# A change to a kernel

A Trainium2 kernel in Tile. Each change is traced through the code before it is run; then its result is given, and at the end why.

## The inputs

From the reference program:

~~~python
D_MODEL = 1024
BATCH = 1
SEQ = 2048
DEPTH = 1
HEAD_DIM = 64
N_HEADS_A = 8
N_KV_A = 2
N_HEADS_B = 8
N_KV_B = 2
WIDTH_A = N_HEADS_A * HEAD_DIM
WIDTH_B = N_HEADS_B * HEAD_DIM
MIX_WIDTH = WIDTH_A + WIDTH_B
Q_BLOCK = 128
WINDOW = 128
GRID_W = 64
ROPE_THETA = 10000.0
EPS = 1e-6
D_FF = ((8 * D_MODEL + 3 * 256 - 1) // (3 * 256)) * 256
IN_COLS = (N_HEADS_A + 2 * N_KV_A + N_HEADS_B + 2 * N_KV_B) * HEAD_DIM
SPLITS = tuple(int(s) for s in np.cumsum([WIDTH_A, N_KV_A * HEAD_DIM, N_KV_A * HEAD_DIM,
                                           WIDTH_B, N_KV_B * HEAD_DIM])[:])
kernel_name = "hybrid_axial_global_windowed_sink_gqa_encoder"
_drawn_inputs = setup_inputs
def setup_inputs(seed: int = 0) -> dict:
    key = jax.random.key(seed)
    ks = jax.random.split(key, 16)
    f32 = jnp.float32
    def gain(k, n):
        return 1.0 + 0.05 * jax.random.normal(k, (DEPTH, n), f32)
    def dense(k, fan_in, fan_out):
        return jax.random.normal(k, (DEPTH, fan_in, fan_out), f32) * fan_in ** -0.5
    return {
        "x": jax.random.normal(ks[0], (BATCH, SEQ, D_MODEL), f32),
        "norm_mix_pre": gain(ks[1], D_MODEL),
        "w_in": dense(ks[2], D_MODEL, IN_COLS),
        "q_norm_a": gain(ks[3], HEAD_DIM),
        "k_norm_a": gain(ks[4], HEAD_DIM),
        "sink_b": 0.5 * jax.random.normal(ks[5], (DEPTH, N_HEADS_B), f32),
        "group_norm_a": gain(ks[6], WIDTH_A),
        "group_norm_b": gain(ks[7], WIDTH_B),
        "w_out": dense(ks[8], MIX_WIDTH, D_MODEL),
        "norm_mix_post": gain(ks[9], D_MODEL),
        "norm_ffn_pre": gain(ks[10], D_MODEL),
        "w_gate": dense(ks[11], D_MODEL, D_FF),
        "w_up": dense(ks[12], D_MODEL, D_FF),
        "w_down": dense(ks[13], D_FF, D_MODEL),
        "norm_ffn_post": gain(ks[14], D_MODEL),
    }
def setup_inputs(seed=0):
    import zlib
    import numpy as np
    out = dict(_drawn_inputs(seed))
    spreads = {}
    factors = {'sink_b': 8.0}
    for name, (base, spread) in spreads.items():
        noise = np.random.default_rng([zlib.crc32(name.encode()), seed]).standard_normal(out[name].shape)
        drawn = base * np.exp(spread * noise) if base else spread * noise
        out[name] = __import__('jax').numpy.asarray(drawn.astype(out[name].dtype))
    for name, factor in factors.items():
        out[name] = (out[name] * factor).astype(out[name].dtype)
    return out
~~~

## The kernel

This version passes the check below. Parts that the changes do not touch are left out, as marked.

~~~python
from contextlib import ExitStack
import numpy as np
import concourse.bass as bass
import concourse.tile as tile
from concourse import mybir
from concourse.masks import make_identity
from concourse._compat import with_exitstack
F32 = mybir.dt.float32
F32R = mybir.dt.float32r
AF = mybir.ActivationFunctionType
ALU = mybir.AluOpType
AX = mybir.AxisListType
PSUM = bass.MemoryType.PSUM
DRAM = bass.MemoryType.DRAM
P = 128
S = 2048
D = 1024
NT = S // P
NK = D // P
HD = 64
DFF = 2816
NFF = DFF // P
CH = 512
NCH = S // CH
TPC = CH // P
EPS = 1e-6
SAFE_SCORE = 40.0
AHEAD = 3
LATE = 2
HP = 0
GAP = 400
# ... lines 32 to 37 stand in the diff
    return ap.bitcast(F32R)
ROWS = (slice(0, HD), slice(HD, P))
def mix(*streams):
    live = [[0.0, total, gen] for total, gen in streams]
    while live:
        s = min(live, key=lambda e: e[0] / e[1])
        try:
            s[0] += next(s[2])
        except StopIteration:
            live.remove(s)
def chain(*gens):
    for g in gens:
        yield from g
class Layer:
    def __init__(self, ctx, tc, ins, out):
# ... lines 53 to 55 left out
        nc = self.nc
        dram = ctx.enter_context(tc.tile_pool(name="dram", bufs=1, space=DRAM))
        def scratch(name, shape, n):
            return [dram.tile(shape, F32, name=f"{name}{i}") for i in range(n)]
        self.QA = scratch("QA", [P, 2, 512], NT)
        self.K1D = scratch("K1D", [4, P, 2, P], NT // 4)
        self.K2D = scratch("K2D", [4, HD + 1, 2, P], NT // 4)
        self.VD = scratch("VD", [4, P, 2, 192], NT // 4)
        self.OB = scratch("OB", [P, 512], NT)
# ... lines 65 to 70 stand in the diff
        make_identity(nc, self.ident)
        self.z1 = cp.tile([P, P], F32R, name="z1")
        nc.vector.memset(f32(self.z1)[:, 0:HD], 0.0)
        nc.vector.memset(f32(self.z1)[:, HD:P], 1.0)
        self.ones2 = cp.tile([P, 2], F32, name="ones2")
        nc.vector.memset(self.ones2, 1.0)
        self.mhalf = cp.tile([P, 16], F32, name="mhalf")
        nc.vector.memset(self.mhalf, -0.5)
        self.sink_b = cp.tile([P, 8], F32, name="sink_b")
        self.sink_c = cp.tile([8, 1], F32, name="sink_c")
# ... lines 81 to 86 stand in the diff
        p = c.enter_context(self.tc.tile_pool(name=name, bufs=bufs, side=side, reuse_waits="tile", **kw))
        return p, c.close
    def load(self, dst, src):
        self.nc.sync.dma_start(out=dst, in_=src)
    def bcast_row(self, dst, src):
        self.load(dst, src.partition_broadcast(P))
    def rsqrt(self, out, ssq, n, w):
        nc = self.nc
        ms = self.sm.tile([P, 16], F32, tag="ms", name="ms")
        nc.vector.tensor_scalar(ms[:, :w], ssq, 1.0 / n, EPS, op0=ALU.mult, op1=ALU.add)
        nc.gpsimd.tensor_tensor(out, ms[:, :w], self.mhalf[:, :w], op=ALU.pow)
    def bank(self, pool, tag, bufs=1):
        return pool.tile([P, 512], F32, tag=tag, bufs=bufs, name=tag)
    def mm_bank(self):
        return self.bank(self.ps, "mm", 3)
    def run(self):
        nc, tc = self.nc, self.tc
        self.ps, close_ps = self.pool("ps", psum=True)
        self.bp, close_b = self.pool("bp", 2)
        ps_p, close_pp = self.pool("ps_p", psum=True, side="right")
        self.ps_p = ps_p
        self.wp, close_w = self.pool("wp", 2, side="right")
        self.load(self.gpre, self.i["norm_mix_pre"].rearrange("(k p) -> p k", p=P))
# ... lines 110 to 115 left out
        self.load_w_in(2, NK)
        for g in (self.prep(0), self.prep(1)):
            for _ in g:
                pass
        mix((2 * 15552, self.proj((0, 1))), (24000, self.wait(20000, self.prep(2))))
        for t in range(2, NT):
# ... lines 122 to 128 left out
            b += [self.prep(t + 1)] if t + 1 < NT else []
            b += [self.bmax(t - 2)]
            mix((15552, self.proj((t,))), (10500, chain(*b)))
        for _ in chain(self.battn(NT - 3), self.heads(NT - 1)):
            pass
        close_w()
        close_pp()
        self.ap, close_a = self.pool("ap", 2, side="right")
        self.ps_a, close_pa = self.pool("ps_a", psum=True, side="right")
        self.load_kv()
        reg = nc.values_load(self.flag[0:1, 0:1], min_val=0, max_val=1)
        with tc.If(reg > 0):
            self.shifts()
        self.load_shift(0)
        tail = chain(self.bmax(NT - 2), self.battn(NT - 2), self.bmax(NT - 1), self.battn(NT - 1))
        self.stream = self.attn()
        self.unit = 0
        mix((18000, tail), (36000, self.take(32 + LAG)))
# ... lines 147 to 167 stand in the diff
    def small_consts(self):
        nc = self.nc
        gains = self.sm.tile([1, 2, HD], F32, tag="gains", bufs=1, name="gains")
        big = self.sm.tile([1, 4], F32, tag="big", bufs=1, name="big")
        for j, nm in enumerate(("q_norm_a", "k_norm_a")):
            self.load(gains[:, j], self.i[nm].rearrange("(o d) -> o d", o=1))
        nc.vector.tensor_tensor(gains, gains, gains, op=ALU.mult)
        nc.vector.tensor_reduce(big[:, 0:2], gains, axis=AX.X, op=ALU.max)
# ... lines 176 to 181 stand in the diff
            for h in range(2):
                self.load(self.gg[ROWS[h], 4 * j:4 * j + 4],
                          self.i[nm][256 * h:256 * h + 256].rearrange("(p d) -> d p", d=HD))
    def b_consts(self):
        nc, bp = self.nc, self.bp
        self.G = self.wp.tile([P, 2, 2, HD], F32, tag="G", bufs=1, name="G")
        for j, nm in enumerate(("q_norm_a", "k_norm_a")):
            self.bcast_row(self.G[:, j, 0, :], self.i[nm])
            self.bcast_row(self.G[:, j, 1, 0:32], self.i[nm][32:64])
            self.bcast_row(self.G[:, j, 1, 32:64], self.i[nm][0:32])
        nc.vector.tensor_scalar(self.G[:, 0], self.G[:, 0], 0.125, None, op0=ALU.mult)
        self.band = bp.tile([P, 3 * P], F32, tag="band", bufs=1, name="band")
        nc.gpsimd.memset(self.band, 0.0)
        for cs, sg in ((slice(0, P), 1), (slice(2 * P, 3 * P), -1)):
            nc.gpsimd.affine_select(out=self.band[:, cs], in_=self.band[:, cs], pattern=[[sg, P]],
# ... lines 197 to 199 left out
        for t in range(NT):
            self.load(self.SH[t], zero)
# ... lines 202 to 214 left out
    def load_w_in(self, k0, k1):
        nc, wp = self.nc, self.wp
        w_in = self.i["w_in"].rearrange("(k p) n -> p k n", p=P)
        if k0 == 0:
            self.w_hi = wp.tile([P, NK, 1536], F32R, tag="w_hi", bufs=1, name="w_hi")
            self.w_lo = wp.tile([P, NK, 1536], F32R, tag="w_lo", bufs=1, name="w_lo")
        for k in range(k0, k1):
            for n in range(3):
                raw = self.bp.tile([P, 512], F32, tag=("pf", "ph", "pl")[n], bufs=2, name="wraw")
                if n < 2:
                    self.load(raw, w_in[:, k, 768 * n:768 * n + 512])
                    outs = [[w[:, k, n * 512:(n + 1) * 512].rearrange("p (q g d) -> p g q d", g=2, d=HD)[:, g]
                             for g in range(2)] for w in (self.w_hi, self.w_lo)]
                    srcs = [raw[:, g * 256:(g + 1) * 256].rearrange("p (q d) -> p q d", d=HD) for g in range(2)]
                else:
                    self.load(raw.rearrange("p (a c) -> p a c", a=2),
                              w_in[:, k].rearrange("p (a c) -> p a c", a=2)[:, :, 512:768])
                    outs = [[w[:, k, 1024:1536]] for w in (self.w_hi, self.w_lo)]
                    srcs = [raw]
                for src, hi, lo in zip(srcs, *outs):
                    nc.scalar.activation(hi, src, AF.Copy, scale=self.gpre[:, k:k + 1])
                    nc.vector.scalar_tensor_tensor(lo, src, self.gpre[:, k:k + 1], f32(hi),
                                                   op0=ALU.mult, op1=ALU.subtract)
    def load_x(self, t):
        if t < NT and t not in self.xts:
            x_t = self.wp.tile([P, D], F32, tag="x", name="x_t")
            self.load(x_t, self.i["x"][t * P:(t + 1) * P, :])
            self.xts[t] = x_t
    def prep(self, t):
        nc, wp, sm = self.nc, self.wp, self.sm
        self.load_x(t)
        x_t = self.xts[t]
        tab = wp.tile([P, 4, HD], F32, tag="tab", name="tab")
        self.load(tab, self.i["rope"][t * P:(t + 1) * P])
        hl = []
        for h in range(2):
            tp = self.bank(self.ps, "oo", 2) if t == 2 else self.mm_bank()
            for k in range(4):
                nc.tensor.transpose(out=tp[:, k * P:(k + 1) * P],
                                    in_=x_t[:, (h * 4 + k) * P:(h * 4 + k + 1) * P], identity=self.ident)
            xh = wp.tile([P, 4, P], F32R, tag="xh", bufs=4, name="xh")
            xl = wp.tile([P, 4, P], F32R, tag="xl", bufs=4, name="xl")
            tpv = tp.rearrange("p (k c) -> p k c", k=4)
            nc.scalar.activation(xh, tpv, AF.Copy)
            nc.vector.tensor_tensor(xl, tpv, f32(xh), op=ALU.subtract)
            hl.append((xh, xl))
            yield 436
        ssq = sm.tile([P, 1], F32, tag="ssq", name="ssq")
        nc.scalar.activation(x_t, x_t, AF.Square, accum_out=ssq)
        rstd = sm.tile([P, 2], F32, tag="rstd", name="rstd")
        self.rsqrt(rstd[:, 0:1], ssq, D, 1)
        nc.vector.tensor_scalar(rstd[:, 1:2], rstd[:, 0:1], 0.125, None, op0=ALU.mult)
        TA = wp.tile([P, 2, 2, HD], F32, tag="TA", bufs=1, name="TA")
        nc.gpsimd.tensor_tensor(TA, tab[:, 0:2].unsqueeze(1).broadcast_to([P, 2, 2, HD]), self.G, op=ALU.mult)
# ... lines 269 to 288 left out
    def evac(self, t, pq):
# ... lines 290 to 298 left out
        for j, hi, lo in ((0, va[:, :, HD:P], va[:, :, 0:HD]), (1, vb[:, :, 0, 0:HD], vb[:, :, 1, 0:HD])):
            src = kv[:, j, P:2 * P].rearrange("p (g d) -> p g d", g=2)
# ... lines 301 to 308 left out
    def rope(self, t):
        nc, wp, sm = self.nc, self.wp, self.sm
        hl, rstd, tab, TA = self.pre.pop(t)
# ... lines 312 to 314 left out
        sq = wp.tile([P, 640], F32, tag="rs", bufs=1, name="sq")
# ... lines 316 to 320 left out
        nc.vector.tensor_tensor(a3, a3, f.unsqueeze(2).broadcast_to([P, 10, HD]), op=ALU.mult)
        res = []
        for grp in (1, 0):
            src = nat[:, grp, :].rearrange("p (h d) -> p h d", d=HD)
# ... lines 325 to 342 left out
    def heads(self, t):
# ... lines 344 to 348 left out
        for j, src in ((1, rb), (0, ra)):
            nc.tensor.transpose(out=tk[:, j, :], in_=src[:, 8:10, :].rearrange("p h d -> p (h d)"),
                                identity=self.ident)
# ... lines 352 to 371 left out
        for src, R in ((rb, RB), (ra, RA)):
            tp = self.mm_bank()
# ... lines 374 to 385 left out
    def bmax(self, t):
        nc, bp, sm = self.nc, self.bp, self.sm
# ... lines 388 to 392 left out
        lo = 1 if t == 0 else 0
        hi = 2 if t == NT - 1 else 3
# ... lines 395 to 398 left out
        for h in range(8):
# ... lines 400 to 403 left out
            nc.vector.tensor_tensor_reduce(out=sc[:, 0:n], in0=sc[:, 0:n], in1=self.band[:, lo * P:hi * P],
                                           op0=ALU.add, op1=ALU.max, scale=1.0, scalar=-3.0e38,
                                           accum_out=mx[:, h:h + 1])
            yield 163
        nc.vector.tensor_tensor(mx, mx, self.sink_b, op=ALU.max)
        tp = self.mm_bank()
# ... lines 410 to 423 left out
    def battn(self, t):
# ... lines 425 to 431 left out
        for u in range(len(units) + 2):
# ... lines 433 to 450 left out
            if u >= 2:
# ... lines 452 to 456 left out
                V = self.VB[kb % self.NR]
# ... lines 458 to 470 left out
    def load_kv(self):
# ... lines 472 to 474 left out
        self.V = ap.tile([P, NT, 2, 192], F32R, tag="V", bufs=1, name="V")
        self.qt, self.fin = {}, {}
        self.nxy, self.ns = 0, 0
        for q in range(NT // 4):
            ts = slice(4 * q, 4 * q + 4)
# ... lines 480 to 484 left out
    def shifts(self):
        nc, ap, sm = self.nc, self.ap, self.sm
        for t in range(NT):
# ... lines 488 to 500 left out
            tp = self.mm_bank()
# ... lines 502 to 528 left out
        for _ in range(2):
# ... lines 530 to 532 left out
    def take(self, stop):
        while self.unit < stop:
            try:
                with self.tc.high_priority(offset=HP):
                    c = next(self.stream)
            except StopIteration:
                return
            yield c
    def normalize(self, o, den, j):
        cs = slice(j * P, (j + 1) * P)
        self.nc.vector.reciprocal(den[:, cs], den[:, cs])
        self.nc.vector.tensor_tensor(o[:, cs], o[:, cs], den[:, cs], op=ALU.mult)
    def attn(self):
        nc, ap = self.nc, self.ap
        units = [(t, g, kt) for t in range(NT) for g in range(2) for kt in range(NT)]
        pend, acc, XY, out, later, norm = {}, {}, {}, {}, {}, {}
        for u in range(len(units) + AHEAD + LATE + 6):
            self.unit = u
            if u < len(units):
# ... lines 552 to 565 left out
                else:
                    nc.scalar.activation(ph, sc, AF.Copy)
                nc.vector.tensor_tensor(pl, sc, f32(ph), op=ALU.subtract)
                if kt in POOL_KT:
                    a = acc.get((t, g))
                    if a is None:
                        acc[t, g] = ph
                    elif a.dtype == F32R:
                        acc[t, g] = ap.tile([P, 512], F32, tag="acc", name="acc")
                        nc.gpsimd.tensor_tensor(acc[t, g], f32(a), f32(ph), op=ALU.add)
                    else:
                        nc.gpsimd.tensor_tensor(a, a, f32(ph), op=ALU.add)
                pend[u] = ph, pl
                yield 432
            if 0 <= u - AHEAD < len(units):
                t, g, kt = units[u - AHEAD]
                ph, pl = pend.pop(u - AHEAD)
                f, l = kt == 0, kt == NT - 1
                if f:
                    XY[t, g] = self.xy_banks(t)
                X, Y = XY[t, g]
                nc.tensor.matmul(X, lhsT=self.V[:, kt, g, 0:P], rhs=ph, start=f, stop=l)
                nc.tensor.matmul(Y, lhsT=self.V[:, kt, g, HD:192], rhs=pl, start=f, stop=False)
                if kt not in POOL_KT:
                    nc.tensor.matmul(Y, lhsT=self.z1, rhs=ph, start=False, stop=False)
                if l:
                    if g == 0:
                        out[t] = (ap.tile([P, 512], F32, tag="oa", bufs=2, name="oa"),
                                  ap.tile([P, 512], F32, tag="dena", bufs=1, name="dena"))
                    oa = out[t][0]
                    nc.scalar.activation(oa[ROWS[g]], X[HD:P], AF.Copy)
                    nc.vector.tensor_tensor(oa[ROWS[g]], X[0:HD], oa[ROWS[g]], op=ALU.add)
                    later[u + LATE] = t, g
                yield 432
            if u in later:
                t, g = later.pop(u)
                oa, den = out[t]
                X, Y = XY.pop((t, g))
                a = acc.pop((t, g))
                ah = ap.tile([P, 512], F32R, tag="aha", bufs=1, name="aha")
                al = ap.tile([P, 512], F32R, tag="ala", bufs=1, name="ala")
                nc.scalar.activation(ah, a, AF.Copy)
                nc.vector.tensor_tensor(al, a, f32(ah), op=ALU.subtract)
                nc.tensor.matmul(Y, lhsT=self.z1, rhs=ah, start=False, stop=False)
                nc.tensor.matmul(Y, lhsT=self.z1, rhs=al, start=False, stop=True)
                nc.scalar.activation(den[ROWS[g]], Y[HD:P], AF.Copy)
                nc.vector.tensor_tensor(oa[ROWS[g]], Y[0:HD], oa[ROWS[g]], op=ALU.add)
                if g == 1:
                    norm[u + 1] = t, oa, den, 0
                yield 432
            if u in norm:
                t, oa, den, j = norm.pop(u)
                self.normalize(oa, den, j)
                if j < 3:
                    norm[u + 1] = t, oa, den, j + 1
                else:
                    self.fin[t] = oa
    def load_w_out(self):
        nc, op = self.nc, self.op
# ... lines 625 to 631 stand in the diff
            nc.scalar.activation(self.wo_hi[:, j], raw, AF.Copy, scale=self.gg[:, j:j + 1])
            nc.vector.scalar_tensor_tensor(self.wo_lo[:, j], raw, self.gg[:, j:j + 1], f32(self.wo_hi[:, j]),
                                           op0=ALU.mult, op1=ALU.subtract)
    def outproj(self, t):
        nc, op, sm = self.nc, self.op, self.sm
        ob = op.tile([P, 512], F32, tag="ob", bufs=1, name="ob")
        self.load(ob, self.OB[t])
        gs = self.bank(self.ps_a, "ow")
        hl = []
        for j, o in ((1, ob), (0, self.fin.pop(t))):
            h_ = op.tile([P, 512], F32R, tag="oh", name="oh")
            l_ = op.tile([P, 512], F32R, tag="ol", name="ol")
            nc.scalar.activation(h_, o, AF.Copy)
            yield GAP
            nc.vector.tensor_tensor(l_, o, f32(h_), op=ALU.subtract)
            yield GAP
            sq = op.tile([P, 512], F32, tag="sqo", bufs=1, name="sqo")
            nc.scalar.activation(sq, o, AF.Square)
            yield GAP
            rd = op.tile([P, P], F32, tag="rd", bufs=1, name="rd")
            nc.vector.tensor_reduce(rd, sq.rearrange("p (h c) -> p c h", h=4), axis=AX.X, op=ALU.add)
            nc.tensor.matmul(gs[:, 2 * j:2 * j + 2], lhsT=rd, rhs=self.ones2, start=True, stop=True)
            hl.append((h_, l_))
            yield 430
        hl = hl[::-1]
        rg = sm.tile([P, 4], F32, tag="rg", name="rg")
        self.rsqrt(rg, gs[:, 0:4], 512, 4)
        mix_ = op.tile([P, D], F32, tag="mix", bufs=1, name="mix")
        for n in range(2):
            cs = slice(n * 512, (n + 1) * 512)
            for j in range(2):
                h_, l_ = hl[j]
                ps = self.bank(self.ps_a, "ow")
                for p in range(4):
                    pc = slice(p * P, (p + 1) * P)
                    k = 4 * j + p
                    nc.tensor.matmul(ps, lhsT=h_[:, pc], rhs=self.wo_hi[:, k, cs], start=(p == 0), stop=False)
                    yield 216
                    nc.tensor.matmul(ps, lhsT=h_[:, pc], rhs=self.wo_lo[:, k, cs], start=False, stop=False)
                    yield 216
                    nc.tensor.matmul(ps, lhsT=l_[:, pc], rhs=self.wo_hi[:, k, cs], start=False, stop=(p == 3))
                    yield 216
                if j == 0:
                    nc.scalar.activation(mix_[:, cs], ps, AF.Copy, scale=rg[:, 0:1])
                else:
                    nc.vector.scalar_tensor_tensor(mix_[:, cs], ps, rg[:, 2:3], mix_[:, cs],
# ... lines 678 to 822 stand in the diff
_INS = ["x", "norm_mix_pre", "w_in", "q_norm_a", "k_norm_a", "sink_b", "group_norm_a", "group_norm_b", "w_out",
        "norm_mix_post", "norm_ffn_pre", "w_gate", "w_up", "w_down", "norm_ffn_post"]
def rope_tables():
    rows = S // 64
    row = np.repeat(np.arange(rows, dtype=np.float32), 64)
    col = np.tile(np.arange(64, dtype=np.float32), rows)
    fa = (10000.0 ** (-np.arange(16) / 16)).astype(np.float32)
    fb = (10000.0 ** (-np.arange(32) / 32)).astype(np.float32)
    ang_a = np.concatenate([row[:, None] * fa[None], col[:, None] * fa[None]], axis=-1)
    ang_b = np.arange(S, dtype=np.float32)[:, None] * fb[None]
    t = np.empty((S, 4, HD), np.float32)
# ... lines 834 to 838 left out
def kernel(**inputs):
    import concourse.bacc as _bacc
    from concourse.bass_utils import run_bass_kernel_spmd as _run
# ... lines 842 to 850 left out
    out = nc.dram_tensor("out_0_dram", (S, D), F32, kind="ExternalOutput").ap()
# ... lines 852 to 854 left out
    return r.results[0]["out_0_dram"].reshape(1, S, D)
~~~

## The check

Each version is built for the chip and then run in the instruction-level simulator with its race detector on. The run must end, and the outputs must be finite and agree with the reference within bounds. A version can fail by a data race, a semaphore race, a deadlock, NaN or inf, wrong values, a read of memory that it has not written, or a refusal by the build. The simulator fills memory that was never written with NaN and refuses most reads of bytes that still belong to an earlier tile. Tile gives a tile its slot at its first write; tiles of one tag take their slots in the order in which the code first writes them, while other ready work may be reordered; a deadlock over slots is found when the kernel is built.

## Change 1, to the kernel above

~~~diff
--- before.py
+++ after.py
@@ -32,6 +32,13 @@
 LAG = AHEAD + LATE + 7
 POOL_KT = tuple(k for k in range(NT) if k not in (7, 14, 15))
 DVE_HI = ()
+PREP_NS = 500
+GU_ORDER = (1, 6, 2, 7, 5, 4, 3)
+FX_P = (1, 6)
+W_BUFS = 5
+WD_BUFS = 18
+TAIL = 3
+XR = 3
 def f32(ap):
     return ap.bitcast(F32)
 def r32(ap):
@@ -65,6 +72,9 @@
         self.SH = scratch("SH", [8, P], NT)
         self.MX = scratch("MX", [P, D], NT)
         self.X2 = scratch("X2", [P, D], NT)
+        self.XA = [scratch(f"XA{c}_", [P, 2, 4, P], 4) for c in range(2)]
+        self.XB = [scratch(f"XB{c}_", [P, 5, 4, P], 4) for c in range(2)]
+        self.AC = [scratch(f"AC{c}_", [P, 7, CH], NFF // 2) for c in range(2)]
         cp = ctx.enter_context(tc.tile_pool(name="const", bufs=1))
         self.sm = ctx.enter_context(tc.tile_pool(name="small", bufs=3))
         self.ident = cp.tile([P, P], F32, name="ident")
@@ -81,6 +91,7 @@
         self.flag = cp.tile([1, 1], mybir.dt.int32, name="flag")
         self.gg = cp.tile([P, 8], F32, name="gg")
         self.gpre = cp.tile([P, NK], F32, name="gpre")
+        self.gf = cp.tile([P, NK], F32, name="gf")
     def pool(self, name, bufs=1, side="left", psum=False):
         kw = {"space": PSUM} if psum else {}
         c = ExitStack()
@@ -147,21 +158,51 @@
         close_b()
         self.op, close_op = self.pool("op", 2)
         self.load_w_out()
+        self.ffn_consts(self.op)
+        early = {6 + (i * 8) // 8: i for i in range(8)}
         for t in range(1, NT):
-            mix((33000, self.take(32 * t + 32 + LAG)), (11300 + 9 * GAP, self.outproj(t - 1)))
+            side = [self.outproj(t - 1)]
+            if t in early:
+                side.append(self.ffn_prep(early[t], lambda: self.op.tile([P, D], F32, tag="xr", bufs=XR, name="xr"),
+                                          lambda: self.bank(self.ps_a, "ow")))
+            mix((33000, self.take(32 * t + 32 + LAG)), (11300 + 9 * GAP + 8 * PREP_NS * (len(side) - 1), chain(*side)))
         for _ in self.take(1 << 30):
             pass
         close_a()
         close_ps()
-        self.fp, close_f = self.pool("fp", 2, side="right")
+        self.wg = self.i["w_gate"].rearrange("(k p) n -> p k n", p=P)
+        self.wu = self.i["w_up"].rearrange("(k p) n -> p k n", p=P)
+        self.fx, close_fx = self.pool("fx", side="right")
         self.ps_g, close_g = self.pool("ps_g", psum=True)
-        self.ffn_consts()
-        mix((12000, self.outproj(NT - 1)), (12000, self.ffn_prep(0)))
+        self.ngu = 0
+        for _ in self.outproj(NT - 1):
+            pass
         close_op()
         close_pa()
-        self.run_ffn()
+        self.fl, close_fl = self.pool("fl")
+        self.ps_h, close_h = self.pool("ps_h", psum=True, side="right")
+        self.ffn_consts(self.fl)
+        NJ = NFF // 2
+        for c in range(2):
+            X = {}
+            def sweep(c=c, X=X):
+                for j in range(NJ):
+                    yield from self.gate_up(c, j, X, j == 0)
+            if c == 0:
+                prep = chain(*(self.ffn_prep(t, self.st, self.gu_bank) for t in range(8, NT)))
+                mix((NJ * 56 * 648, sweep()), (8 * 9 * PREP_NS, self.wait(3000, prep)))
+            else:
+                for _ in sweep():
+                    pass
+        close_fl()
+        close_fx()
+        self.fd, close_fd = self.pool("fd", side="right")
+        self.gfp = self.fd.tile([P, D], F32, tag="gfp", bufs=1, name="gfp")
+        self.bcast_row(self.gfp, self.i["norm_ffn_post"])
+        self.down()
+        close_fd()
+        close_h()
         close_g()
-        close_f()
     def wait(self, ns, gen):
         yield ns
         yield from gen
@@ -176,6 +217,7 @@
         nc.vector.tensor_tensor(big[:, 2:3], big[:, 0:1], big[:, 1:2], op=ALU.mult)
         nc.vector.tensor_scalar(big[:, 3:4], big[:, 2:3], (SAFE_SCORE / 8.0) ** 2, None, op0=ALU.is_gt)
         nc.vector.tensor_copy(self.flag, big[:, 3:4])
+        self.load(self.gf, self.i["norm_ffn_pre"].rearrange("(k p) -> p k", p=P))
         self.bcast_row(self.sink_b, self.i["sink_b"])
         self.load(self.sink_c, self.i["sink_b"].rearrange("(p o) -> p o", o=1))
         for j, nm in ((0, "group_norm_a"), (1, "group_norm_b")):
@@ -625,7 +667,7 @@
         self.wo_hi = op.tile([P, 8, D], F32R, tag="wo_hi", bufs=1, name="wo_hi")
         self.wo_lo = op.tile([P, 8, D], F32R, tag="wo_lo", bufs=1, name="wo_lo")
         for j in range(8):
-            raw = op.tile([P, D], F32, tag="xr", name="woraw")
+            raw = op.tile([P, D], F32, tag="xr", bufs=XR, name="woraw")
             for h in range(2):
                 r0 = 512 * (j // 4) + 256 * h + HD * (j % 4)
                 self.load(raw[ROWS[h]], self.i["w_out"][r0:r0 + HD])
@@ -678,145 +720,260 @@
                                                    op0=ALU.mult, op1=ALU.add)
                 yield GAP
         self.load(self.MX[t], mix_)
-    def ffn_consts(self):
-        self.gf = self.fp.tile([P, D], F32, tag="gf", bufs=1, name="gf")
-        self.bcast_row(self.gf, self.i["norm_ffn_pre"])
-        self.gpost = self.fp.tile([P, D], F32, tag="gpost", bufs=1, name="gpost")
+    def ffn_consts(self, pool):
+        self.gpost = pool.tile([P, D], F32, tag="gpost", bufs=1, name="gpost")
         self.bcast_row(self.gpost, self.i["norm_mix_post"])
-        self.wg = self.i["w_gate"].rearrange("(k p) n -> p k n", p=P)
-        self.wu = self.i["w_up"].rearrange("(k p) n -> p k n", p=P)
-        self.wd = self.i["w_down"].rearrange("(f p) n -> p f n", p=P)
-    def run_ffn(self):
-        self.fl, close_fl = self.pool("fl", 2)
-        self.ps_d, close_d = self.pool("ps_d", psum=True, side="right")
-        self.gfp = self.fl.tile([P, D], F32, tag="gfp", bufs=1, name="gfp")
-        self.bcast_row(self.gfp, self.i["norm_ffn_post"])
-        for ch in range(NCH):
-            h = self.h
-            a = []
-            for f in range(NFF):
-                a.append(self.gate_up(h, f))
-            stash, sq = {}, {}
-            for n in range(2):
-                acc = self.down(a, n, ch == NCH - 1 and n == 1)
-                self.finish(ch, n, acc, stash, sq)
-                if n == 0 and ch + 1 < NCH:
-                    for _ in self.ffn_prep(ch + 1):
-                        pass
-        close_fl()
-        close_d()
-    def ffn_prep(self, ch):
-        nc, fp, sm = self.nc, self.fp, self.sm
-        hh = fp.tile([P, NK, CH], F32R, tag="hh", bufs=1, name="hh")
-        hl = fp.tile([P, NK, CH], F32R, tag="hl", bufs=1, name="hl")
-        self.h = hh, hl
-        for i in range(TPC):
-            t = ch * TPC + i
-            m_t = fp.tile([P, D], F32, tag="mix", bufs=1, name="mix_t")
-            self.load(m_t, self.MX[t])
-            x_t = fp.tile([P, D], F32, tag="x2", name="x2")
-            self.load(x_t, self.i["x"][t * P:(t + 1) * P, :])
-            s2 = sm.tile([P, 2], F32, tag="s2", name="s2")
-            r2 = sm.tile([P, 2], F32, tag="r2", name="r2")
-            for j in range(2):
-                for n in range(2):
-                    junk = fp.tile([P, 512], F32, tag="silu", name="junkp")
-                    cs = slice(n * 512, (n + 1) * 512)
-                    s1 = sm.tile([P, 2], F32, tag="s1", name="s1") if n == 0 else s1
-                    nc.scalar.activation(junk, (m_t, x_t)[j][:, cs], AF.Square, accum_out=s1[:, n:n + 1])
-                nc.vector.tensor_tensor(s2[:, j:j + 1], s1[:, 0:1], s1[:, 1:2], op=ALU.add)
-                self.rsqrt(r2[:, j:j + 1], s2[:, j:j + 1], D, 1)
-                if j == 0:
-                    nc.vector.scalar_tensor_tensor(m_t, m_t, r2[:, 0:1], self.gpost, op0=ALU.mult, op1=ALU.mult)
-                    nc.vector.tensor_tensor(x_t, x_t, m_t, op=ALU.add)
-                    self.load(self.X2[t], x_t)
-            nc.vector.scalar_tensor_tensor(x_t, x_t, r2[:, 1:2], self.gf, op0=ALU.mult, op1=ALU.mult)
-            for b in range(2):
-                tp = self.bank(self.ps_g, "gu", 4)
+    def ffn_prep(self, t, tile, bank):
+        nc, sm = self.nc, self.sm
+        c, q, late = t // 8, t % 4, t % 8 >= 4
+        m_t = tile()
+        self.load(m_t, self.MX[t])
+        x_t = tile()
+        self.load(x_t, self.i["x"][t * P:(t + 1) * P, :])
+        xt = tile()
+        s2 = sm.tile([P, 2], F32, tag="s2", name="s2")
+        r2 = sm.tile([P, 2], F32, tag="r2", name="r2")
+        nc.scalar.activation(xt, m_t, AF.Square, accum_out=s2[:, 0:1])
+        self.rsqrt(r2[:, 0:1], s2[:, 0:1], D, 1)
+        yield PREP_NS
+        nc.vector.scalar_tensor_tensor(m_t, m_t, r2[:, 0:1], self.gpost, op0=ALU.mult, op1=ALU.mult)
+        yield PREP_NS
+        nc.vector.tensor_tensor(x_t, x_t, m_t, op=ALU.add)
+        self.load(self.X2[t], x_t)
+        yield PREP_NS
+        nc.scalar.activation(xt, x_t, AF.Square, accum_out=s2[:, 1:2])
+        self.rsqrt(r2[:, 1:2], s2[:, 1:2], D, 1)
+        yield PREP_NS
+        nc.vector.tensor_scalar(x_t, x_t, r2[:, 1:2], None, op0=ALU.mult)
+        xv = xt.rearrange("p (s k c) -> p s k c", s=2, k=4)
+        yield PREP_NS
+        for s in range(2):
+            tp = bank()
+            for k in range(4):
+                nc.tensor.transpose(out=tp[:, k * P:(k + 1) * P],
+                                    in_=x_t[:, (4 * s + k) * P:(4 * s + k + 1) * P], identity=self.ident)
+            nc.vector.tensor_tensor(xv[:, s], tp.rearrange("p (k c) -> p k c", k=4),
+                                    self.gf[:, 4 * s:4 * s + 4].unsqueeze(2).broadcast_to([P, 4, P]), op=ALU.mult)
+            yield PREP_NS
+        if not late:
+            self.load(self.XA[c][q], xv)
+            return
+        self.load(self.XB[c][q][:, 0], xv[:, 1])
+        xo = tile()
+        ov = xo.rearrange("p (s k c) -> p s k c", s=2, k=4)
+        self.load(ov, self.XA[c][q])
+        T = nc.gpsimd.tensor_tensor
+        T(ov[:, 0], xv[:, 0], ov[:, 0], op=ALU.subtract)
+        T(xv[:, 0], xv[:, 1], xv[:, 0], op=ALU.subtract)
+        yield PREP_NS
+        T(xv[:, 1], xv[:, 1], ov[:, 0], op=ALU.subtract)
+        T(ov[:, 1], xv[:, 1], ov[:, 1], op=ALU.subtract)
+        self.load(self.XB[c][q][:, 1:3], xv)
+        self.load(self.XB[c][q][:, 3:5], ov)
+        yield PREP_NS
+    X_SRC = {1: (0, 0), 2: (0, 1), 3: (1, 0), 7: (1, 1), 6: (1, 2), 5: (1, 3), 4: (1, 4)}
+    def x_combo(self, c, p):
+        nc = self.nc
+        pool = self.fx if p in FX_P else self.fl
+        xh = pool.tile([P, 4, CH], F32R, tag=f"xh{p}", bufs=1, name=f"xh{p}")
+        xl = pool.tile([P, 4, CH], F32R, tag=f"xl{p}", bufs=1, name=f"xl{p}")
+        b, s = self.X_SRC[p]
+        for h in range(2):
+            st = self.st().rearrange("p (q k c) -> p q k c", q=2, k=4)
+            for q in range(2):
+                self.load(st[:, q], (self.XA, self.XB)[b][c][2 * h + q][:, s])
+            cs = slice(2 * h * P, (2 * h + 2) * P)
+            hi = xh[:, :, cs].rearrange("p k (q c) -> p q k c", q=2)
+            lo = xl[:, :, cs].rearrange("p k (q c) -> p q k c", q=2)
+            for q in range(2):
+                nc.scalar.activation(hi[:, q], st[:, q], AF.Copy)
+                nc.vector.tensor_tensor(lo[:, q], st[:, q], f32(hi[:, q]), op=ALU.subtract)
+        return xh, xl
+    def st(self):
+        return self.fl.tile([P, D], F32, tag="st", bufs=4, name="st")
+    def w_load(self, w, j):
+        nc, fx = self.nc, self.fx
+        raw = fx.tile([P, NK, 2 * P], F32, tag="wraw", bufs=2, name="wraw")
+        self.load(raw, w[:, :, 2 * P * j:2 * P * (j + 1)])
+        A = {(r, s): raw[:, 4 * s:4 * s + 4, r * P:(r + 1) * P] for r in (0, 1) for s in (0, 1)}
+        S = {i: fx.tile([P, 4, P], F32, tag=f"s{i}", bufs=1, name=f"s{i}") for i in range(1, 5)}
+        self.sums(nc.gpsimd, S, A[0, 0], A[0, 1], A[1, 0], A[1, 1])
+        return {1: A[0, 0], 2: A[0, 1], 3: S[4], 4: A[1, 1], 5: S[1], 6: S[2], 7: S[3]}
+    def sums(self, eng, S, a11, a12, a21, a22):
+        eng.tensor_tensor(S[1], a21, a22, op=ALU.add)
+        eng.tensor_tensor(S[2], S[1], a11, op=ALU.subtract)
+        eng.tensor_tensor(S[3], a11, a21, op=ALU.subtract)
+        eng.tensor_tensor(S[4], a12, S[2], op=ALU.subtract)
+    def gate_up(self, c, j, X, fresh):
+        nc, fx = self.nc, self.fx
+        gate = {}
+        for u, w in enumerate((self.wg, self.wu)):
+            ops = self.w_load(w, j)
+            o = {}
+            def sb(name, bufs):
+                return fx.tile([P, CH], F32, tag=f"{name}{u}", bufs=bufs, name=name)
+            def done(key, src):
+                if u == 0:
+                    nc.scalar.activation(o[key], src, AF.Silu)
+                    gate[key] = o[key]
+                else:
+                    eng = nc.vector if key in ("11", "12") else nc.gpsimd
+                    eng.tensor_tensor(gate[key], gate[key], src, op=ALU.mult)
+            for p in GU_ORDER:
+                if fresh and u == 0:
+                    X[p] = self.x_combo(c, p)
+                xh, xl = X[p]
+                wh = fx.tile([P, 4, P], F32R, tag="wh", bufs=W_BUFS, name="wh")
+                wl = fx.tile([P, 4, P], F32R, tag="wl", bufs=W_BUFS, name="wl")
+                nc.scalar.activation(wh, ops[p], AF.Copy)
+                nc.vector.tensor_tensor(wl, ops[p], f32(wh), op=ALU.subtract)
+                ps = self.gu_bank()
                 for k in range(4):
-                    nc.tensor.transpose(out=tp[:, k * P:(k + 1) * P],
-                                        in_=x_t[:, (4 * b + k) * P:(4 * b + k + 1) * P], identity=self.ident)
-                tpv = tp.rearrange("p (k c) -> p k c", k=4)
-                d = hh[:, 4 * b:4 * b + 4, i * P:(i + 1) * P]
-                nc.scalar.activation(d, tpv, AF.Copy)
-                nc.vector.tensor_tensor(hl[:, 4 * b:4 * b + 4, i * P:(i + 1) * P], tpv, f32(d), op=ALU.subtract)
-                yield 436
-    def gate_up(self, h, f):
-        nc, fp, fl = self.nc, self.fp, self.fl
-        hh, hl = h
-        ps = []
-        for w in (self.wg, self.wu):
-            raw = fp.tile([P, NK, P], F32, tag="wraw", bufs=2, name="wraw")
-            self.load(raw, w[:, :, f * P:(f + 1) * P])
-            wh = fp.tile([P, NK, P], F32R, tag="wh", bufs=3, name="wh")
-            wl = fp.tile([P, NK, P], F32R, tag="wl", bufs=3, name="wl")
-            nc.scalar.activation(wh, raw, AF.Copy)
-            nc.vector.tensor_tensor(wl, raw, f32(wh), op=ALU.subtract)
-            o = self.bank(self.ps_g, "gu", 4)
-            for k in range(NK):
-                nc.tensor.matmul(o, lhsT=wh[:, k, :], rhs=hh[:, k, :], start=(k == 0), stop=False)
-                nc.tensor.matmul(o, lhsT=wh[:, k, :], rhs=hl[:, k, :], start=False, stop=False)
-                nc.tensor.matmul(o, lhsT=wl[:, k, :], rhs=hh[:, k, :], start=False, stop=(k == NK - 1))
-            ps.append(o)
-        s = fp.tile([P, 512], F32, tag="silu", name="silu")
-        nc.scalar.activation(s, ps[0], AF.Silu)
-        nc.vector.tensor_tensor(s, ps[1], s, op=ALU.mult)
-        ah = fl.tile([P, 512], F32R, tag="ah", bufs=NFF, name="ah")
-        al = fl.tile([P, 512], F32R, tag="al", bufs=NFF, name="al")
-        nc.scalar.activation(ah, s, AF.Copy)
-        nc.vector.tensor_tensor(al, s, f32(ah), op=ALU.subtract)
+                    nc.tensor.matmul(ps, lhsT=wh[:, k, :], rhs=xh[:, k, :], start=(k == 0), stop=False)
+                    nc.tensor.matmul(ps, lhsT=wh[:, k, :], rhs=xl[:, k, :], start=False, stop=False)
+                    nc.tensor.matmul(ps, lhsT=wl[:, k, :], rhs=xh[:, k, :], start=False, stop=(k == 3))
+                    yield 648
+                if p == 1:
+                    o["11"] = sb("c11", 2 - u)
+                    nc.scalar.activation(o["11"], ps, AF.Copy)
+                elif p == 6:
+                    o["12"] = sb("c12", 2 - u)
+                    nc.vector.tensor_tensor(o["12"], ps, o["11"], op=ALU.add)
+                elif p == 7:
+                    o["21"] = sb("c21", 2 - u)
+                    nc.vector.tensor_tensor(o["21"], ps, o["12"], op=ALU.add)
+                elif p == 5:
+                    o["22"] = sb("c22", 2 - u)
+                    nc.vector.tensor_tensor(o["22"], ps, o["21"], op=ALU.add)
+                    nc.vector.tensor_tensor(o["12"], ps, o["12"], op=ALU.add)
+                    done("22", o["22"])
+                elif p == 4:
+                    nc.vector.tensor_tensor(o["21"], o["21"], ps, op=ALU.subtract)
+                    done("21", o["21"])
+                elif p == 3:
+                    nc.vector.tensor_tensor(o["12"], ps, o["12"], op=ALU.add)
+                    done("12", o["12"])
+                elif p == 2:
+                    nc.vector.tensor_tensor(o["11"], ps, o["11"], op=ALU.add)
+                    done("11", o["11"])
+        S = dict(zip((1, 2, 3, 4), (o["11"], o["12"], o["21"], o["22"])))
+        self.sums(nc.gpsimd, S, gate["11"], gate["21"], gate["12"], gate["22"])
+        for p, src in ((1, gate["11"]), (2, gate["21"]), (3, S[4]), (4, gate["22"]), (5, S[1]), (6, S[2]), (7, S[3])):
+            self.load(self.AC[c][j][:, p - 1], src)
+    def gu_bank(self):
+        self.ngu += 1
+        return self.bank(self.ps_g, "gu", 5) if self.ngu % 8 < 5 else self.bank(self.ps_h, "gv", 3)
+    NJ = NFF // 2
+    B_SRC = {1: (0, 0), 2: (1, 0), 3: (1, 1)}
+    def wd_quarter(self, j, r, n):
+        st = self.fd.tile([P, CH], F32, tag="wdr", bufs=4, name="wdr")
+        f = 2 * j + r
+        self.load(st, self.i["w_down"][f * P:(f + 1) * P, n * CH:(n + 1) * CH])
+        return st
+    def wd_combo(self, p, j):
+        nc, fd = self.nc, self.fd
+        if p in self.B_SRC:
+            src = self.wd_quarter(j, *self.B_SRC[p])
+        elif p == 5:
+            src = self.T[j] = fd.tile([P, CH], F32, tag=f"T{j}", bufs=1, name=f"T{j}")
+            nc.gpsimd.tensor_tensor(src, self.wd_quarter(j, 0, 1), self.wd_quarter(j, 0, 0), op=ALU.subtract)
+        elif p == 6:
+            src = self.T[j]
+            nc.gpsimd.tensor_tensor(src, self.wd_quarter(j, 1, 1), src, op=ALU.subtract)
+        elif p == 4:
+            src = self.T[j]
+            nc.gpsimd.tensor_tensor(src, src, self.wd_quarter(j, 1, 0), op=ALU.subtract)
+        else:
+            src, b = self.wd_quarter(j, 1, 1), self.wd_quarter(j, 0, 1)
+            nc.gpsimd.tensor_tensor(src, src, b, op=ALU.subtract)
+        wh = fd.tile([P, CH], F32R, tag="wdh", bufs=WD_BUFS, name="wdh")
+        wl = fd.tile([P, CH], F32R, tag="wdl", bufs=WD_BUFS, name="wdl")
+        nc.scalar.activation(wh, src, AF.Copy)
+        nc.vector.tensor_tensor(wl, src, f32(wh), op=ALU.subtract)
+        return wh, wl
+    def a_combo(self, p, c, j):
+        nc, fd = self.nc, self.fd
+        st = fd.tile([P, CH], F32, tag="ar", bufs=3, name="ar")
+        self.load(st, self.AC[c][j][:, p - 1])
+        ah = fd.tile([P, CH], F32R, tag="ah", bufs=4, name="ah")
+        al = fd.tile([P, CH], F32R, tag="al", bufs=4, name="al")
+        nc.scalar.activation(ah, st, AF.Copy)
+        nc.vector.tensor_tensor(al, st, f32(ah), op=ALU.subtract)
         return ah, al
-    def down(self, a, n, last):
-        nc, fp = self.nc, self.fp
-        cs = slice(n * 512, (n + 1) * 512)
-        acc = [self.bank(self.ps_d, "dn", 3) if i < 3 else self.bank(self.ps_g, "dn3") for i in range(TPC)]
-        GROUP = 3
-        ends = list(range(1, NFF - GROUP + 1)) + [NFF] if last else list(range(1, NFF + 1))
-        f0 = 0
-        for f1 in ends:
-            ws = []
-            for f in range(f0, f1):
-                if f % 2 == 0:
-                    raw = fp.tile([P, 2, 512], F32, tag="wraw", bufs=2, name="wdraw")
-                    self.load(raw, self.wd[:, f:f + 2, cs])
-                wh = fp.tile([P, 512], F32R, tag="wdh", bufs=GROUP, name="wdh")
-                wl = self.fl.tile([P, 512], F32R, tag="wdl", bufs=GROUP, name="wdl")
-                nc.scalar.activation(wh, raw[:, f % 2, :], AF.Copy)
-                nc.vector.tensor_tensor(wl, raw[:, f % 2, :], f32(wh), op=ALU.subtract)
-                ws.append((f, wh, wl))
-            for i in range(TPC):
-                tok = slice(i * P, (i + 1) * P)
-                for f, wh, wl in ws:
-                    ah, al = a[f]
-                    nc.tensor.matmul(acc[i], lhsT=ah[:, tok], rhs=wh, start=(f == 0), stop=False)
-                    nc.tensor.matmul(acc[i], lhsT=ah[:, tok], rhs=wl, start=False, stop=False)
-                    nc.tensor.matmul(acc[i], lhsT=al[:, tok], rhs=wh, start=False, stop=(f == NFF - 1))
-            f0 = f1
+    def down_product(self, p, c, W, last=False):
+        nc = self.nc
+        acc = [self.gu_bank() for _ in range(4)]
+        ends = list(range(1, self.NJ - TAIL + 1)) + [self.NJ] if last else range(1, self.NJ + 1)
+        j0 = 0
+        for j1 in ends:
+            ops = []
+            for j in range(j0, j1):
+                if (p, j) not in W:
+                    W[p, j] = self.wd_combo(p, j)
+                ops.append((j, *self.a_combo(p, c, j), *W[p, j]))
+            for i in range(4):
+                ts = slice(i * P, (i + 1) * P)
+                for j, ah, al, wh, wl in ops:
+                    nc.tensor.matmul(acc[i], lhsT=ah[:, ts], rhs=wh, start=(j == 0), stop=False)
+                    nc.tensor.matmul(acc[i], lhsT=ah[:, ts], rhs=wl, start=False, stop=False)
+                    nc.tensor.matmul(acc[i], lhsT=al[:, ts], rhs=wh, start=False, stop=(j == self.NJ - 1))
+            j0 = j1
         return acc
-    def finish(self, ch, n, acc, stash, sq):
-        nc, fp, fl, sm = self.nc, self.fp, self.fl, self.sm
-        for i in range(TPC):
-            t = ch * TPC + i
-            if n == 0:
-                sq[i] = sm.tile([P, 2], F32, tag="fsq", bufs=5, name="fsq")
-                stash[i] = fl.tile([P, 512], F32, tag="stash", bufs=TPC, name="stash")
-                nc.scalar.activation(stash[i], acc[i], AF.Square, accum_out=sq[i][:, 0:1])
-                nc.vector.tensor_copy(stash[i], acc[i])
-                continue
-            x_t = fp.tile([P, D], F32, tag="x2", name="x2f")
-            self.load(x_t, self.X2[t])
-            junk = fp.tile([P, 512], F32, tag="silu", name="junkf")
-            nc.scalar.activation(junk, acc[i], AF.Square, accum_out=sq[i][:, 1:2])
-            s1 = sm.tile([P, 1], F32, tag="fs1", name="fs1")
-            nc.vector.tensor_tensor(s1, sq[i][:, 0:1], sq[i][:, 1:2], op=ALU.add)
-            r = sm.tile([P, 1], F32, tag="fr", name="fr")
-            self.rsqrt(r, s1, D, 1)
-            nc.vector.scalar_tensor_tensor(stash[i], stash[i], r, self.gfp[:, 0:512], op0=ALU.mult, op1=ALU.mult)
-            nc.vector.tensor_tensor(x_t[:, 0:512], x_t[:, 0:512], stash[i], op=ALU.add)
-            y = fp.tile([P, 512], F32, tag="silu", name="yf")
-            nc.vector.scalar_tensor_tensor(y, acc[i], r, self.gfp[:, 512:], op0=ALU.mult, op1=ALU.mult)
-            nc.vector.tensor_tensor(x_t[:, 512:], x_t[:, 512:], y, op=ALU.add)
-            self.load(self.out[t * P:(t + 1) * P, :], x_t)
+    def down(self):
+        nc, fd = self.nc, self.fd
+        self.T, W = {}, {}
+        C = [[fd.tile([P, 4, CH], F32, tag=f"C{c}{i}", bufs=1, name=f"C{c}{i}") for i in range(4)] for c in range(2)]
+        V = nc.vector.tensor_tensor
+        for p in (1, 5, 6, 7, 4):
+            for c in range(2):
+                acc = self.down_product(p, c, W)
+                p1, p5, u2, u4 = C[c]
+                for i in range(4):
+                    a = acc[i]
+                    if p == 1:
+                        nc.scalar.activation(p1[:, i], a, AF.Copy)
+                    elif p == 5:
+                        nc.scalar.activation(p5[:, i], a, AF.Copy)
+                    elif p == 6:
+                        V(u2[:, i], a, p1[:, i], op=ALU.add)
+                        V(u4[:, i], u2[:, i], p5[:, i], op=ALU.add)
+                    elif p == 7:
+                        V(u2[:, i], a, u2[:, i], op=ALU.add)
+                        V(p5[:, i], u2[:, i], p5[:, i], op=ALU.add)
+                    else:
+                        V(u2[:, i], u2[:, i], a, op=ALU.subtract)
+            W = {}
+        for c in range(2):
+            p1, c22, c21, u4 = C[c]
+            acc = self.down_product(3, c, W)
+            for i in range(4):
+                V(u4[:, i], acc[i], u4[:, i], op=ALU.add)
+            for i in range(4):
+                self.finish(8 * c + 4 + i, c21[:, i], c22[:, i])
+        W = {}
+        for c in range(2):
+            p1, c22, c21, u4 = C[c]
+            acc = self.down_product(2, c, W, last=(c == 1))
+            for i in range(4):
+                V(p1[:, i], acc[i], p1[:, i], op=ALU.add)
+                self.finish(8 * c + i, p1[:, i], u4[:, i])
+    def finish(self, t, y0, y1):
+        nc, fd, sm = self.nc, self.fd, self.sm
+        x_t = fd.tile([P, D], F32, tag="x2", bufs=2, name="x2f")
+        self.load(x_t, self.X2[t])
+        sq = sm.tile([P, 2], F32, tag="fsq", name="fsq")
+        s1 = sm.tile([P, 1], F32, tag="fs1", name="fs1")
+        r = sm.tile([P, 1], F32, tag="fr", name="fr")
+        for n, y in enumerate((y0, y1)):
+            junk = fd.tile([P, CH], F32, tag="junk", bufs=1, name="junkf")
+            nc.scalar.activation(junk, y, AF.Square, accum_out=sq[:, n:n + 1])
+        nc.vector.tensor_tensor(s1, sq[:, 0:1], sq[:, 1:2], op=ALU.add)
+        self.rsqrt(r, s1, D, 1)
+        for n, y in enumerate((y0, y1)):
+            cs = slice(n * CH, (n + 1) * CH)
+            nc.vector.scalar_tensor_tensor(y, y, r, self.gfp[:, cs], op0=ALU.mult, op1=ALU.mult)
+            nc.gpsimd.tensor_tensor(x_t[:, cs], x_t[:, cs], y, op=ALU.add)
+        self.load(self.out[t * P:(t + 1) * P, :], x_t)
 @with_exitstack
 def encoder_layer(ctx: ExitStack, tc: tile.TileContext, ins, out):
     Layer(ctx, tc, ins, out).run()
~~~

### Trace

1. The hunks, in order.
 - Constants: `PREP_NS`, `GU_ORDER`, `FX_P`, `W_BUFS`, `WD_BUFS`, `TAIL`, `XR`.
 - DRAM scratch `XA`, `XB`, `AC`; const tile `gf` [P, 8], loaded in `small_consts`.
 - `run`: eight `ffn_prep` calls move beside attention on bank "ow" and op tag "xr" (bufs 2 to 3); new pools `fx`, `ps_h`, `fd` beside `fl` and `ps_g`; two chunks of 1024 tokens replace four of 512.
 - `ffn_prep`, `gate_up`, `down` and `finish` are rewritten as seven-product block multiplications, with tags such as `st`, `s1..s4`, `wh`, `c11..c22`, `wdr`, `T{j}`, `wdh`, `ar`, `C{c}{i}`.

2. Is the gate/up algebra right? `w_load` gives A11=`A[0,0]`, A12=`A[0,1]`, and so on: row = feature block, column = half of D. `sums` forms S1=A21+A22, S2=S1−A11, S3=A11−A21, S4=A12−S2. A late prep, with xv=(B12,B22) and ov=(B11,B21), makes in turn ov0=B12−B11 (T1), xv0=B22−B12 (T3), xv1=B22−T1 (T2), ov1=T2−B21 (T4). XB slots are 0=B22, 1=T3, 2=T2, 3=T1, 4=T4. `X_SRC` maps 3→0, 7→1, 6→2, 5→3, 4→4, which matches the weight operands {3:S4, 7:S3, 6:S2, 5:S1, 4:A22}.
 Following `GU_ORDER`:
 - p1 gives c11=P1.
 - p6 gives c12=P1+P6.
 - p2 finishes c11=P1+P2.
 - p7 gives c21=c12+P7.
 - p5 gives c22=c21+P5 and c12+=P5.
 - p4 gives c21−=P4.
 - p3 gives c12+=P3.
 These are the Winograd outputs. c21 reads c12 before p5 adds to it, as required.

3. Is the down algebra right? The left matrix is token half by feature block, so the argument order `gate["11"], gate["21"], gate["12"], gate["22"]` is the needed transpose. AC index p−1 holds A11, A12, S4, A22, S1, S2, S3. On the weight side p5 makes B12−B11, p6 B22−T1, p4 T2−B21 and p7 B22−B12; the order (1,5,6,7,4) rewrites `T[j]` only forwards. Accumulators: u2=P6+P1, u4=u2+P5, then u2+=P7, p5=u2+P5 (C22), u2−=P4 (C21), u4+=P3 (C12), p1+=P2 (C11). The unpacking `p1, c22, c21, u4` agrees, and `finish(8*c+4+i, c21, c22)` addresses the late half. Feature f=2j+r matches the 256-column slice of w_gate.

4. Who writes each DRAM scratch before its first read? `early` is {6:0, …, 13:7}. At t=6 `outproj(5)` runs and prep 0 reads MX[0], stored at t=1; at t=13 prep 7 reads MX[7], stored at t=8. Preps 0–3 write XA[0]; preps 4–7 read it and write XB[0]. MX[15] is stored before the second mix. Preps 8–15 fill XA[1] and XB[1] inside the c=0 mix, and the c=1 sweep starts only after `mix` drains both. All seven AC columns are stored for j=0..10 before `down`. X2[t] is stored by every prep. All are Tile DRAM tiles, so these dependencies are tracked.

5. Can slots deadlock? With "xr" at 3, a late prep takes m_t, x_t, xt, then xo; the last use of m_t is the add into x_t, before xo's first DMA, so xo gets its slot.
 "st" has 4 and is shared by the preps and `x_combo`. A prep holds at most three across a yield; the two staging tiles of `x_combo` can pass through the one remaining slot, since the readers of the first write `xh`/`xl` and need no further st tile. In fact the wait of 3000 out of 36000 delays the first prep to about 33000 of the sweep's 399168, past the 28 groups that build X at c=0.
 At c=1 each `xh{p}` slot waits for c=0 matmuls already issued.

6. Weight tags. `wh` and `wl` (5 each) live for one product. The `s1..s4` tiles, one slot each, wait at u=1 for ACT and DVE readers of u=0, which depend on nothing later on GpSimd. The u=1 c-tiles become scratch S for the AC sums after `done` has consumed them, and the next j waits for their stores. `wdh` holds 11 tiles over both c; 18 slots leave 7, and the eighth of the next p needs p's j=0, last read earlier at c=1. The tail group is j=8..10: three `ah` out of four, three `ar` out of three, no shortage.

7. PSUM. Tags "mm" 3 and "oo" 2 account for five banks of the closed `ps`; `gu` takes 5 on the left while `ps_a` stays on the right, and `gv` takes 3 after `close_pa`. Banks run in a cycle of eight, five `gu` and three `gv`; a down product takes four consecutive ones, so the next has the other four while the first is evacuated. Each gate/up or down accumulation has a bank to itself, with `start` only on its first matmul, so no other group's first_mm clears its bits (the Trainium skill's PSUM page: first_mm clears the whole bank's bits on the quadrants written). Prep banks are separate tiles, or "ow" in sequence after `outproj` by `chain`.

8. Engine legality. GpSimd cannot touch PSUM. In the changed code its operands are `xv`, `ov`, raw slices, S tiles, `gate`/`o` tiles, `wdr`, `T`, `x_t`/`y` and, in `rsqrt`, `ms`, `mhalf` and `r2`/`r`, all SBUF. The `src` of `done` is `o[key]`, never `ps`. Each DVE instruction has at most one PSUM input. Matmul outputs are 512 fp32, one bank.

9. Does SBUF hold? In KiB:
 - fx: 32 (xh/xl) + 16 + 8 + 20 + 24 = 100. fl: 16 + 4 + 80 = 100. Sum 200. The passing fp was 4+4+32+4+8+4+8+12+12+6 = 94 and fl 4+44+44+6+8 = 106, also 200, with nearly equal const and small pools.
 - fd: 4 + 8 + 22 + 36 + 36 + 6 + 8 + 8 + 64 + 8 + 2 = 202, or 206848 bytes. The Trainium skill's SBUF page gives about 208 KiB, leaving about 6,000 bytes. Const is 512+512+64 and seven or so padded 32-byte tiles, 1312 in all. Printed small tags come to about 1504 (gains 512, big 32, ms 192, eight others of 96). About 3,200 remain for small tags in left-out lines, which are mostly per-partition statistics. Probably fits, not proven.
 - op grows by 8 KiB beside `ap`, whose tiles are partly left out; that total cannot be formed. op + fx is 96.5 + 100, which fits.

10. Smaller places. `gf` is laid out (k p)→p k, and after the transpose partition is p, so the broadcast multiply is the right gain; r2 is applied per token before the transpose. The in-place `x_t` rescale waits for the X2 store through tracking, and so does xv[:,1] for the XB[:,0] store. `gpost` is rebuilt in `fl` after the op copy's last reader. The hi/lo splits remain, so the extra subtractions cost only a few fp32-level bits.

11. Weighing: no race, cycle or wrong block was found. What remains is the unseen part of SBUF, in `ap` and `small`, which would show as a build refusal, and some rounding growth. The riskiest new access is the late prep's read of XA, closed by `self.load(self.XA[c][q], xv)` four preps earlier. The forecast is a pass.

Verdict before the run: it passes the check (chance of passing: 82 in 100).

### Result

The version passed the check.

## Why change 1 passed

A near version deadlocked:

~~~text
DeadlockException: Deadlock detected!
Tile xr_12715 (needed by I-12716, InstTensorTensor from kernel.py::772) is waiting for a slot of tag 'xr' (without tag= or offset=, a tile's tag is its name) of pool 'op' (bufs=3); all of that tag's slots are held by xr_12658, xr_12709, xr_12711.
Tile ob_14272 (needed by I-14273, InstDMACopy from kernel.py::101) is waiting for a slot of tag 'ob' (without tag= or offset=, a tile's tag is its name) of pool 'op' (bufs=1); all of that tag's slots are held by ob_13755.
[cut]
~~~

From that version to this one (the hunks that bear on the fault; 5 others are left out):

~~~diff
--- before.py
+++ after.py
@@ -763,16 +763,14 @@
         ov = xo.rearrange("p (s k c) -> p s k c", s=2, k=4)
         self.load(ov, self.XA[c][q])
-        for j in range(2):
-            d = tile().rearrange("p (s k c) -> p s k c", s=2, k=4)
-            if j == 0:
-                nc.gpsimd.tensor_tensor(d[:, 0], xv[:, 0], ov[:, 0], op=ALU.subtract)
-                nc.gpsimd.tensor_tensor(d[:, 1], xv[:, 1], xv[:, 0], op=ALU.subtract)
-                d0 = d
-            else:
-                nc.gpsimd.tensor_tensor(d[:, 0], xv[:, 1], d0[:, 0], op=ALU.subtract)
-                nc.gpsimd.tensor_tensor(d[:, 1], d[:, 0], ov[:, 1], op=ALU.subtract)
-            self.load(self.XB[c][q][:, 1 + 2 * j:3 + 2 * j], d)
-            yield PREP_NS
-    X_SRC = {1: (0, 0), 2: (0, 1), 3: (1, 0), 5: (1, 1), 7: (1, 2), 6: (1, 3), 4: (1, 4)}
+        T = nc.gpsimd.tensor_tensor
+        T(ov[:, 0], xv[:, 0], ov[:, 0], op=ALU.subtract)
+        T(xv[:, 0], xv[:, 1], xv[:, 0], op=ALU.subtract)
+        yield PREP_NS
+        T(xv[:, 1], xv[:, 1], ov[:, 0], op=ALU.subtract)
+        T(ov[:, 1], xv[:, 1], ov[:, 1], op=ALU.subtract)
+        self.load(self.XB[c][q][:, 1:3], xv)
+        self.load(self.XB[c][q][:, 3:5], ov)
+        yield PREP_NS
+    X_SRC = {1: (0, 0), 2: (0, 1), 3: (1, 0), 7: (1, 1), 6: (1, 2), 5: (1, 3), 4: (1, 4)}
     def x_combo(self, c, p):
         nc = self.nc
~~~

The tightest place is a late `ffn_prep` beside attention, where tag "xr" of pool `op` has `bufs=XR`, 3 slots. It takes m_t, x_t, xt, then xo. The last reader of m_t is `nc.vector.tensor_tensor(x_t, x_t, m_t, op=ALU.add)`, before xo's first write, so xo finds a slot.

The four differences are then made in place, for example `T(xv[:, 1], xv[:, 1], ov[:, 0], op=ALU.subtract)`, so no fifth tile is needed.

The near version called `d = tile()` twice. After the transposes and the X2 store x_t is free, and the first d can take its slot. The second d is first written by `nc.gpsimd.tensor_tensor(d[:, 0], xv[:, 1], d0[:, 0], op=ALU.subtract)`, while xt and d0 are read by this same line, and xo is still to be read by `ov[:, 1]` in the next line. That is four live tiles in three slots.

The message fits: xr_12715, needed by I-12716, an InstTensorTensor, waits on xr_12658, xr_12709 and xr_12711, likely xt, xo and d0. The waiting ob_14272 is likely a later `outproj` held up behind it. The deciding rule is in the message: a tile waits until a slot of its tag is free.

On a chip. No chip run of this version is shown, and a pass in the simulator leaves that open.

The trace in hindsight. Step 5 decided it: it counted m_t, x_t, xt and xo and placed the last use of m_t before xo's first DMA. It did not spell out that the in-place differences avoid a fifth tile, though step 2 traced them.

Step 9 rested on left-out lines: 202 KiB in `fd` and about 6,000 bytes to spare recount correctly, but `ap` is printed only in part and some small tags are not printed. The pass settles that space suffices, and that the added subtractions stay within the check's bounds.

To carry over. When a generator takes several tiles of one tag, count those still to be read at each new tile's first write against `bufs`; in-place results can remove the extra tile, provided every old value is read before it is overwritten.
